# A change to a kernel

A Trainium2 kernel in raw Bass. Each change is traced through the code before it is run; then its result is given, and at the end why.

## The inputs

From the reference program:

~~~python
D_MODEL = 1024
BATCH = 1
SEQ = 512
DEPTH = 1
CHUNK = 64
MEM_LEN = 256
MIX_DIM = D_MODEL
GLA_HEADS = 4
GLA_DV = MIX_DIM // 2 // GLA_HEADS
GLA_DK = GLA_DV // 2
GLA_GATE_RANK = 16
GLA_TAU = 16.0
SB_HEADS = 8
SB_HD = MIX_DIM // 2 // SB_HEADS
SB_BLOCK = 128
MEM_HEADS = 4
MEM_HD = D_MODEL // MEM_HEADS
N_EXPERTS = 32
TOP_K = 4
D_EXPERT = D_MODEL
SWIGLU_LIMIT = 7.0
SWIGLU_ALPHA = 1.702
EXPERT_BLOCK = 128
EPS = 1e-5
Q_G = GLA_HEADS * GLA_DK
V_G = GLA_HEADS * GLA_DV
SB_W = SB_HEADS * SB_HD
IN_SPLITS = (Q_G, Q_G, V_G, GLA_GATE_RANK, V_G, SB_W, SB_W, SB_W)
IN_DIM = sum(IN_SPLITS)
IN_OFFSETS = tuple(int(v) for v in np.cumsum(IN_SPLITS)[:-1])
kernel_name = "hybrid_gla_stickbreak_moe_block"
_drawn_inputs = setup_inputs
def setup_inputs(seed: int = 0) -> dict:
    key = jax.random.key(seed)
    ks = jax.random.split(key, 24)
    def nrm(k, shape, scale):
        return jax.random.normal(k, shape, jnp.float32) * scale
    def gain(k, shape):
        return 1.0 + 0.05 * jax.random.normal(k, shape, jnp.float32)
    L = DEPTH
    return {
        'x': nrm(ks[0], (BATCH, SEQ, D_MODEL), 1.0),
        'mem': nrm(ks[1], (BATCH, MEM_LEN, D_MODEL), 1.0),
        'g_mix': gain(ks[2], (L, D_MODEL)),
        'w_in': nrm(ks[3], (L, D_MODEL, IN_DIM), D_MODEL ** -0.5),
        'w_gla_gate': nrm(ks[4], (L, GLA_GATE_RANK, Q_G), GLA_GATE_RANK ** -0.5),
        'b_gla_gate': nrm(ks[5], (L, Q_G), 0.5),
        'g_gla_head': gain(ks[6], (L, GLA_DV)),
        'w_out': nrm(ks[7], (L, MIX_DIM, D_MODEL), MIX_DIM ** -0.5),
        'g_mem_q': gain(ks[8], (L, D_MODEL)),
        'g_mem_kv': gain(ks[9], (L, D_MODEL)),
        'w_mq': nrm(ks[10], (L, D_MODEL, MEM_HEADS * MEM_HD), D_MODEL ** -0.5),
        'w_mk': nrm(ks[11], (L, D_MODEL, MEM_HEADS * MEM_HD), D_MODEL ** -0.5),
        'w_mv': nrm(ks[12], (L, D_MODEL, MEM_HEADS * MEM_HD), D_MODEL ** -0.5),
        'w_mo': nrm(ks[13], (L, MEM_HEADS * MEM_HD, D_MODEL), (MEM_HEADS * MEM_HD) ** -0.5),
        'g_ffn': gain(ks[14], (L, D_MODEL)),
        'w_router': nrm(ks[15], (L, D_MODEL, N_EXPERTS), D_MODEL ** -0.5),
        'b_router': nrm(ks[16], (L, N_EXPERTS), 0.01),
        'w_gu': nrm(ks[17], (L, N_EXPERTS, D_MODEL, 2 * D_EXPERT), D_MODEL ** -0.5),
        'b_gu': nrm(ks[18], (L, N_EXPERTS, 2 * D_EXPERT), 0.02),
        'w_down': nrm(ks[19], (L, N_EXPERTS, D_EXPERT, D_MODEL), D_EXPERT ** -0.5),
        'b_down': nrm(ks[20], (L, N_EXPERTS, D_MODEL), 0.02),
        'g_final': gain(ks[21], (D_MODEL,)),
    }
def setup_inputs(seed=0):
    import zlib
    import numpy as np
    out = dict(_drawn_inputs(seed))
    spreads = {}
    factors = {'b_gu': 5.846, 'b_down': 6.682}
    for name, (base, spread) in spreads.items():
        noise = np.random.default_rng([zlib.crc32(name.encode()), seed]).standard_normal(out[name].shape)
        drawn = base * np.exp(spread * noise) if base else spread * noise
        out[name] = __import__('jax').numpy.asarray(drawn.astype(out[name].dtype))
    for name, factor in factors.items():
        out[name] = (out[name] * factor).astype(out[name].dtype)
    return out
~~~

## The kernel

This version passes the check below. Parts that the changes do not touch are left out, as marked.

~~~python
from contextlib import ExitStack
import numpy as np
import concourse.bass as bass
from concourse import mybir
F32 = mybir.dt.float32
F32R = mybir.dt.float32r
I32 = mybir.dt.int32
U32 = mybir.dt.uint32
ALU = mybir.AluOpType
ACT = mybir.ActivationFunctionType
AX = mybir.AxisListType
P = 128
T = 512
TT = T // P
D = 1024
KT = D // P
M = 256
MT_ = M // P
# ... lines 19 to 24 left out
E = 32
K = 4
C = 80
CS = 64
CX = 32
CP = CS + CX
STATIC = 2
BIG = 16
BASE_PAIRS = (E - STATIC) // 2
OVER_BLOCKS = (T - CS) // CS
MORE = 32
# ... lines 36 to 42 stand in the diff
class Banks:
    def __init__(self):
        self.names, self.bank, self.taker, self.before = [], {}, {}, {}
        self.last, self.next = {}, 0
    def add(self, name, taker, pool=tuple(range(8))):
        b = pool[self.next % len(pool)]
        self.next += 1
        self.before[name] = self.last.get(b)
        self.last[b] = name
        self.names.append(name)
        self.bank[name], self.taker[name] = b, taker
# ... lines 54 to 101 left out
        for half in range(2):
# ... lines 103 to 129 left out
SB_SEG = [(0, 0, 0), (1, 0, 512), (2, 0, 896), (2, 256, 1152)]
SB_COLS = 1280
def build(nc, x, mem, g_mix, w_in, w_gla_gate, b_gla_gate, g_gla_head, w_out, g_mem_q, g_mem_kv,
          w_mq, w_mk, w_mv, w_mo, g_ffn, w_router, b_router, w_gu, b_gu, w_down, b_down, g_final,
# ... lines 134 to 140 stand in the diff
        def sem(name):
            return ctx.enter_context(nc.semaphore(name))
        ring = sb("ring", [P, 6, 4096])
        scratch = ring[:, 4:6, :].rearrange("p a b -> p (a b)")
        x_at = nc.sbuf_base
        ring_at = x_at - 4 * 6 * 4096
        X = sb("X", [P, TT, D])
        a_at = nc.sbuf_base
        A = sb("A", [P, 4096])
        h_at = nc.sbuf_base
        H = sb("H", [P, KT, T])
# ... lines 152 to 155 left out
        vg_at = nc.sbuf_base
        VGb = sb("VGb", [P, 2048])
        RGb = sb("RGb", [P, 2048])
        STb = sb("STb", [P, 2048])
# ... lines 160 to 166 stand in the diff
        neg_tri = sb("neg_tri", [P, P])
        neg_ones = sb("neg_ones", [P, P])
        chunk_after = sb("chunk_after", [P, P])
        before = sb("before", [P, P])
# ... lines 171 to 202 left out
        vm = STb[:, :].rearrange("p (i d) -> p i d", i=MT_)
# ... lines 204 to 211 left out
        pick_rank = QGb[:, 544:560]
# ... lines 213 to 220 left out
        pad_row = QGb[:, 972:973]
        neg_slot = QGb[:, 973:974]
        b_rt = QGb[:, 976:1008]
# ... lines 224 to 230 stand in the diff
        gates_T = STb[P - E:P, 1536:2048]
        bias_rows = H[P - E:P, 6:8, :].rearrange("p a b -> p (a b)")
        no_rows = H[0:P - E, 6:8, :].rearrange("p a b -> p (a b)")
# ... lines 234 to 250 left out
        pick_slot = QGb[:, 744:760]
        pick_has = QGb[:, 760:776]
# ... lines 253 to 275 stand in the diff
        gl_rows = [A[:, 0:1536], VGb[:, 0:1536]]
        gate_t = [A[:, 1536:2304], RGb[:, 0:768]]
# ... lines 278 to 285 stand in the diff
        scratch_r = ring_r[:, 4:6, :].rearrange("p a b -> p (a b)")
        sb_hi = [scratch_r[:, 2560 * b:2560 * b + SB_COLS] for b in range(2)]
        sb_lo = [scratch_r[:, 2560 * b + SB_COLS:2560 * b + 2 * SB_COLS] for b in range(2)]
        neg_tri_r = nc.alloc_sbuf_tensor_at("neg_tri_r", [P, P], F32R, offset=tri_at)
# ... lines 290 to 297 left out
        km_hi = nc.alloc_sbuf_tensor_at("km_hi", [P, KT, M], F32R, offset=vg_at + 8192)
        km_lo = nc.alloc_sbuf_tensor_at("km_lo", [P, KT, M], F32R, offset=v_at)
        vm_hi = nc.alloc_sbuf_tensor_at("vm_hi", [P, MT_, D], F32R, offset=vg_at)
        vm_lo = nc.alloc_sbuf_tensor_at("vm_lo", [P, MT_, D], F32R, offset=vg_at + 16384)
# ... lines 302 to 311 stand in the diff
        s_const = sem("constants_built")
        s_x = [sem(f"x_tile_loaded_{i}") for i in range(TT)]
# ... lines 314 to 330 left out
        s_gfin = sem("g_final_loaded")
# ... lines 332 to 366 left out
        s_pthi = sem("turned_probs_hi_ready")
# ... lines 368 to 375 stand in the diff
        s_picks = sem("picks_ready")
        s_gatee = sem("gates_by_expert_ready")
        s_upto = sem("pick_counts_summed")
        s_onehot = sem("tile_pick_onehots_ready")
# ... lines 380 to 401 left out
        s_yhi = sem("item_y_hi_ready")
# ... lines 403 to 412 stand in the diff
        s_xfin = sem("last_item_rows_added")
# ... lines 414 to 416 left out
        class Chain:
            def __init__(self, engine, semaphore):
                self.engine, self.sem, self.n = engine, semaphore, 0
            def inc(self, ins):
                self.n += 1
                ins.then_inc(self.sem, 1)
            def wait(self):
                self.engine.wait_ge(self.sem, self.n)
            def link(self, ins):
                self.inc(ins)
                self.wait()
        def wait_filled(eng, name):
            eng.wait_ge(s_full, plan.filled(name))
# ... lines 430 to 498 left out
        def _(sp):
            for part in range(4):
                ks = slice(2 * part, 2 * part + 2)
                sp.dma_start(xT[:, ks, :], x_t[:, ks, :]).then_inc(s_xT[part], 16)
                sp.dma_start(slot(0)[:, ks, :], w_q[:, ks, :]).then_inc(s_q[part] if part < 3 else s_w[0], 16)
            for n, (s, src, after) in enumerate(LOADS):
                if n == X_AGAIN:
                    for i in range(TT):
                        wait_filled(sp, ("rg", 3))
                        sp.dma_start(X[:, i, :], x[0, i * P:(i + 1) * P, :]).then_inc(s_x[i], 16)
                if after is not None:
                    wait_filled(sp, after)
                if n == 0:
                    continue
                if n == 1:
                    for u in range(2):
                        ks = slice(4 * u, 4 * u + 4)
                        sp.dma_start(slot(s)[:, ks, :], src[:, ks, :]).then_inc(s_w[s] if u else s_khalf, 16)
                    for i in range(TT):
                        sp.dma_start(x_first[:, i, :], x[0, i * P:(i + 1) * P, :]).then_inc(s_x[i], 16)
                    continue
                if n == 2:
                    sp.dma_start(w_glr[:, :, :], cols(w_in, GLR, 16)).then_inc(s_small, 16)
                    sp.dma_start(w_gate[0:16, :], w_gla_gate[0, :, :]).then_inc(s_small, 16)
                    sp.dma_start(w_gate[16:32, :], w_gla_gate[0, :, :]).then_inc(s_small, 16)
                    sp.dma_start(w_gate[32:33, :], b_gla_gate[0:1, :]).then_inc(s_small, 16)
                sp.dma_start(slot(s), src).then_inc(s_w[s], 16)
                if n == 2:
                    sp.dma_start(bguT[:, :, :], b_gu_t).then_inc(s_bgu, 16)
            def load_gu(e, c):
# ... lines 529 to 537 stand in the diff
            for i in range(TT):
                sp.wait_ge(s_xn, TT + i + 1)
                sp.dma_start(rows_dram[i * P:(i + 1) * P, :], xn[:, i, :]).then_inc(s_rowsout, 16)
            for c in range(2):
                wait_filled(sp, SLOT_FREED[c // 2])
                load_down(0, c)
            sp.wait_ge(s_xrow, 16)
            wait_filled(sp, SLOT_FREED[1])
# ... lines 546 to 552 stand in the diff
            sp.wait_ge(s_items, 1)
            pairs = sp.value_load(pairs_less_1_i[0:1, 0:1], min_val=BASE_PAIRS - 1, max_val=MAX_PAIRS - 1) + 1
            def item(t):
                return sp.value_load(item_expert[0:1, bass.ds(t, 1)], min_val=0, max_val=E - 1)
            def load_item_gu(t, e):
                for c in range(4):
                    sp.wait_ge(s_gused, 4 * t - 4 + c + 1)
                    load_gu(e, c)
            def load_item_down(t, e):
                for c in range(4):
                    sp.wait_ge(s_dused, 4 * t - 4 + c + 1)
                    load_down(e, c)
            with sp.Fori(1, pairs + 1) as i:
                load_item_gu(2 * i, item(2 * i))
                load_item_down(2 * i - 1, item(2 * i - 1))
                load_item_gu(2 * i + 1, item(2 * i + 1))
# ... lines 569 to 580 stand in the diff
            sp.wait_ge(s_out, 16 * len(FINAL))
        @block.tensor
        def _(pe):
            mm = nc.tensor.matmul
# ... lines 585 to 665 left out
            def fill(g):
# ... lines 667 to 736 left out
            def sb_seg(h, i, skip=0):
                bk, col, _ = SB_SEG[i]
                n = T - (i + skip) * P
                return psum[:, 3 * (h % 2) + bk, col + skip * P:col + skip * P + n]
            def sb_scores(p):
                for i in range(TT):
                    for u in range(2):
                        r = 64 * u
                        last = mm(sb_seg(u, i), lhsT=ksT[r:r + 64, p, i * P:(i + 1) * P],
                                  rhs=qsT[r:r + 64, p, i * P:T], start=SB_SEG[i][1] == 0, stop=True,
                                  skip_group_check=True)
                last.then_inc(s_sbz, 1)
            def sb_suffix(h):
                pe.wait_ge(s_sblo, h + 1)
                for part in (sb_hi[h % 2], sb_lo[h % 2]):
                    for i in range(TT):
                        for i2 in range(i, TT):
                            o = SB_SEG[i2][2]
                            last = mm(sb_seg(h, i, i2 - i), lhsT=(neg_tri_r if i2 == i else neg_ones_r)[:, :],
                                      rhs=part[:, o:o + T - i2 * P], start=False, stop=True,
                                      skip_group_check=True)
                last.then_inc(s_sbsuf, 1)
            def sb_out(p):
                b = begin(("av", p))
                pe.wait_ge(s_sbam, 2 * p + 2)
                for i in range(TT):
                    o = SB_SEG[i][2]
                    for u in range(2):
                        r, c = 64 * u, (2 * p + u) * 64
                        last = mm(b[r:r + 64, i * P:T], lhsT=vs[:, i, c:c + 64],
                                  rhs=sb_w[u][:, o:o + T - i * P], start=i == 0, stop=i == TT - 1,
                                  skip_group_check=True)
# ... lines 769 to 789 left out
            def out_part(i, f, first, last):
                for j, (a, b) in enumerate(((0, 0), (0, 1), (1, 0))):
                    ins = mm(bank(("y1", i, 0)), lhsT=(MIX_lo if a else H_hi)[:, f, i * P:(i + 1) * P],
                             rhs=chunk_part("out0", b)[:, f, :], start=first and j == 0, stop=last and j == 2,
                             skip_group_check=True)
# ... lines 795 to 930 left out
            def route_table(i):
                b = begin(("table",)) if i == 0 else bank(("table",))
                if i == TT - 1:
# ... lines 934 to 940 stand in the diff
            def route_gates():
                b = begin(("tgate",))
                for i in range(TT):
                    if i % 2 == 0:
# ... lines 945 to 951 stand in the diff
                i = step[1]
# ... lines 953 to 984 left out
            SET = ((3, 4, 5), (0, 1, 2))
            Y = 5
            SPREAD = ((6, 7), (3, 4), (6, 7), (6, 7))
            LAST_BANKS = ((0, 1), (3, 4), (6, 7), (5, 2))
            LAST_Y = 2
            def x_transpose(t, b, big):
                n = C if big else CS
                per = 4 if big else KT
                for k in range(KT):
                    last = nc.tensor.transpose(psum[:, SET[b][k // per], (k % per) * n:(k % per + 1) * n],
                                               x_rows[0:n, k * P:(k + 1) * P], ident[0:n, 0:n])
# ... lines 996 to 1018 stand in the diff
                for k2 in range(2):
# ... lines 1020 to 1038 left out
            def gate_lin(t, b, big, more=True, spreads=False, bias=False, extras=None):
# ... lines 1040 to 1043 left out
                for c in range(4):
# ... lines 1045 to 1047 left out
                    def before_last():
                        if not spreads:
                            return
                        if c == 0 and big:
                            pe.wait_ge(s_yrow, extras)
                        if c == 2:
# ... lines 1054 to 1058 left out
                            pe.wait_ge(s_radd, 2 * t - 5)
                        if c == 3:
                            pe.wait_ge(s_radd, 2 * t - 3)
# ... lines 1062 to 1094 left out
            def down_main(b, c, w, to=Y, before_half=no_wait):
# ... lines 1096 to 1113 left out
            def down(t, b, big, extra_to=SET[1][2], spreads=False):
                def tile_free():
                    if spreads:
                        pe.wait_ge(s_radd, 2 * t)
# ... lines 1118 to 1139 left out
            rows_transpose(0, 0, True)
            gate_lin(1, 1, True)
# ... lines 1142 to 1148 stand in the diff
            wait_emptied(pe, ("gatesT",))
            down(0, 0, True, extra_to=SPREAD[0][0])
# ... lines 1151 to 1153 left out
            pairs = pe.value_load(pairs_less_1_i[0:1, 0:1], min_val=BASE_PAIRS - 1, max_val=MAX_PAIRS - 1) + 1
# ... lines 1155 to 1178 left out
            def tile_free():
                pe.wait_ge(s_radd, 2 * t)
# ... lines 1181 to 1188 left out
            def tiles_free():
                pe.wait_ge(s_radd, 2 * t + 1)
# ... lines 1191 to 1203 left out
        def _(act):
# ... lines 1205 to 1208 left out
            def took(name, ins):
                assert plan.taker[name] == "act"
                ch_took[0] += 1
                assert plan.emptied(name) == ch_took[0], name
                ins.then_inc(s_act_took, 1)
# ... lines 1214 to 1267 left out
            def fill(g):
# ... lines 1269 to 1413 left out
            for hp in range(2):
                for i in range(TT):
                    act.wait_ge(s_smax, TT * hp + i + 1)
                    b = bank(("sc", i, hp))
                    for u in range(2):
                        h = 2 * hp + u
                        c = 4 * i + h
                        ins = go(probs[:, i, h, :], b[:, u * 256:(u + 1) * 256], ACT.Exp,
                                 bias=neg_max[:, c:c + 1], accum_out=row_sum[:, c:c + 1])
# ... lines 1423 to 1526 left out
        def _(dve):
# ... lines 1528 to 1530 left out
            def took(name, ins):
                assert plan.taker[name] == "dve"
                n_took[0] += 1
                assert plan.emptied(name) == n_took[0], name
                ins.then_inc(s_dve_took, 1)
# ... lines 1536 to 1619 left out
            def fill(g):
# ... lines 1621 to 1846 left out
            def over_picks(a, n):
                return a.unsqueeze(2).broadcast_to([P, K, n])
            def choose(i):
# ... lines 1850 to 1863 left out
                v.tensor_single_scalar(neg_v0[:, i:i + 1], top_v[:, i, 0:1], -1.0, ALU.mult).then_inc(s_negv, 1)
# ... lines 1865 to 1880 left out
            def sum_gates(i):
                tile = slice(K * i, K * i + K)
                ch.wait()
                v.reduce_sum(gate_e[:, i, :], pick_rhs[:, tile, 2 * E:3 * E].rearrange("p k e -> p e k"), AX.X)\
                    .then_inc(s_gatee, 1)
            def rank(i):
                tile = slice(K * i, K * i + K)
                wait_filled(dve, ("rk", i))
                ch.wait()
                took(("rk", i), v.tensor_tensor(oh_rank, onehot[:, tile, :],
                                                bank(("rk", i))[:, 0:E].unsqueeze(1).broadcast_to([P, K, E]),
# ... lines 1892 to 1899 stand in the diff
            h3_out(0)
# ... lines 1901 to 1915 left out
            choose(3)
# ... lines 1917 to 1924 stand in the diff
            def first_rows(ins):
                ins.then_inc(s_first, 1)
# ... lines 1927 to 1941 stand in the diff
            wait_filled(dve, ("count",))
            took(("count",), v.tensor_copy(count, bank(("count",))[:, 0:E]))
# ... lines 1944 to 1948 left out
            def overflow():
# ... lines 1950 to 1974 left out
                for n in range(5):
                    a, o = sums[n % 2], 16 - 2 ** n
                    to = sums[(n + 1) % 2][:, 16:48] if n < 4 else over_upto
# ... lines 1978 to 2005 left out
            def overflow_rows():
                ch.wait()
# ... lines 2008 to 2010 left out
                for i in range(TT):
                    tile = slice(K * i, K * i + K)
                    ch.inc(v.tensor_scalar(over_rhs[:, tile, MORE:2 * MORE], in_more[:, tile, :],
                                           tok_less[:, i:i + 1], None, ALU.mult))
# ... lines 2015 to 2029 stand in the diff
            dve.sem_inc(s_radd, 1)
# ... lines 2031 to 2033 left out
                def link(self, ins):
                    self.n += 1
                    ins.then_inc(s_mstep, 1)
                    dve.wait_ge(s_mstep, STEPS * self.t + self.n)
                def finish(self):
                    assert self.n == STEPS
            BANK = (3, 0)
            def xT_out(t, b, big):
                dve.wait_ge(s_xt, t + 1)
                if not isinstance(t, int) or t > 1:
# ... lines 2044 to 2053 stand in the diff
                    ins = v.tensor_tensor(xs[b][:, :, 0:CS], psum[:, BANK[b], :].rearrange("p (k c) -> p k c", k=KT),
                                          gains.broadcast_to([P, KT, CS]), ALU.mult)
# ... lines 2056 to 2058 left out
            def column(t):
                return dve.value_load(item_col[0:1, bass.ds(t, 1)], min_val=0, max_val=COLS - 1)
# ... lines 2061 to 2063 left out
            def add_bias(b, u, to, big):
                bias = bias_col[b][:, 8 * u:8 * u + 8].rearrange("p (h b) -> p b h", h=2).unsqueeze(3)
# ... lines 2066 to 2068 left out
                if big:
                    turned = psum[:, BANK[b] + 2, :].rearrange("p (b u h c) -> p u b h c", b=4, u=2, h=2)
# ... lines 2071 to 2075 left out
            def activate(st, t, b, big):
# ... lines 2077 to 2084 left out
                add_bias(b, 1, lin, big).then_inc(s_ltt, 1)
# ... lines 2086 to 2089 left out
                v.scalar_tensor_tensor(gate, lin, 1.0, gate, ALU.add, ALU.mult).then_inc(s_sact, 1)
            def slot_tokens(b):
                for h in range(2):
                    at = slice(h * CS, h * CS + CS)
# ... lines 2094 to 2109 stand in the diff
                    at = slice(h * CS, h * CS + CS)
                    half = h if b == 0 else 1 - h
                    ins = v.scalar_tensor_tensor(y_lo[at, half, :], psum[at, bank, :], gate_col[b][at, :],
                                                 y_hi[at, half, :].bitcast(F32), ALU.mult, ALU.subtract)
                ins.then_inc(s_ylo, 1)
            SPREAD_AT = (6, 3, 6, 6)
            def add_tile(t, i):
                dve.wait_ge(s_rsc, 2 * t + i + 1)
                banks = psum[:, SPREAD_AT[i]:SPREAD_AT[i] + 2, :].rearrange("p a b -> p (a b)")
                v.tensor_tensor(X[:, i, :], X[:, i, :], banks, ALU.add)\
                    .then_inc(s_radd, 1)
# ... lines 2121 to 2131 stand in the diff
            xT_out(1, 1, True)
            dve.wait_ge(s_bgu, 16)
# ... lines 2134 to 2139 left out
            pairs = dve.value_load(pairs_less_1_i[0:1, 0:1], min_val=BASE_PAIRS - 1, max_val=MAX_PAIRS - 1) + 1
            xT_out(2, 0, False)
            overflow_out()
# ... lines 2143 to 2157 stand in the diff
                return t
            def pair(i):
# ... lines 2160 to 2165 left out
                y_out(t, 0, False)
                columns(st, t + 1, 1, expert(t + 1), column(t + 1))
# ... lines 2168 to 2173 stand in the diff
            xT_out(2 * pairs + 1, 1, False)
            t = small(pairs)
# ... lines 2176 to 2178 left out
            columns(st, t + 1, 1, expert(t + 1), column(t + 1))
            activate(st, t + 1, 1, False)
            st.finish()
# ... lines 2182 to 2197 stand in the diff
                o = half * 512
                dve.wait_ge(s_lastp, n + 1)
                v.tensor_tensor(X[:, i, o:o + 512], X[:, i, o:o + 512], psum[:, bank, :], ALU.add).then_inc(s_xfin, 1)
            def final_rows(n):
                i, a, b = FINAL[n]
                dve.wait_ge(s_fss, i + 1)
                v.scalar_tensor_tensor(xn[:, i, a:b], X[:, i, a:b], rstd[:, i:i + 1], g_fin[:, a:b], ALU.mult,
                                       ALU.mult).then_inc(s_fout, 1)
            for n in range(6):
                add_last(n)
            dve.wait_ge(s_gfin, 16)
# ... lines 2209 to 2214 left out
        def _(pool):
# ... lines 2216 to 2226 left out
            ch.wait()
            def keep(tile, cmp, cm, step, base=0):
                ch.inc(g.affine_select(out=tile, in_=tile, compare_op=cmp, fill=0.0, base=base,
                                       pattern=[[step, P]], channel_multiplier=cm))
# ... lines 2231 to 2234 left out
            ch.wait()
# ... lines 2236 to 2239 left out
            def mask(buf):
                for i in range(TT):
                    o = SB_SEG[i][2]
                    ins = g.affine_select(out=buf[:, o:o + P], in_=buf[:, o:o + P], compare_op=ALU.is_gt,
                                          fill=0.0, base=0, pattern=[[1, P]], channel_multiplier=-1)
# ... lines 2245 to 2252 left out
            for p in range(PAIRS):
                for h in (2 * p, 2 * p + 1):
                    pool.wait_ge(s_sba, h + 1)
                    mask(sb_w[h % 2]).then_inc(s_sbam, 1)
# ... lines 2257 to 2271 stand in the diff
            ch.inc(g.iota(item_col[:, E:COLS], pattern=[[1, MORE]], base=E, channel_multiplier=0))
# ... lines 2273 to 2285 stand in the diff
                pool.wait_ge(s_xt, t)
                g.tensor_copy(gather_idx[0:slots, :], src_row[0:slots, bass.ds(col, 1)]).then_inc(s_gidx, 1)
                pool.wait_ge(s_rowsout, 16 * TT)
                pool.wait_ge(s_gidx, t - 1)
                g.indirect_dma_start(out=x_rows[0:slots, :], out_offset=None, in_=rows_dram[:, :],
# ... lines 2291 to 2304 stand in the diff
            ch.link(g.memset(x_rows, 0.0))
# ... lines 2306 to 2310 left out
            rows_in(2, column(2), CS)
# ... lines 2312 to 2328 stand in the diff
def kernel(**inputs):
# ... lines 2330 to 2352 left out
~~~

## The check

Each version is built for the chip and then run in the instruction-level simulator with its race detector on. The run must end, and the outputs must be finite and agree with the reference within bounds. A version can fail by a data race, a semaphore race, a deadlock, NaN or inf, wrong values, a read of memory that it has not written, or a refusal by the build. The simulator fills memory that was never written with NaN and refuses most reads of bytes that still belong to an earlier tile.

## Change 1, to the kernel above

~~~diff
--- before.py
+++ after.py
@@ -36,7 +36,6 @@
 MAX_ITEMS = E + MORE
 MAX_PAIRS = (MAX_ITEMS - STATIC) // 2
 COLS = MAX_ITEMS
-PADS = C
 LIMIT = 7.0
 ALPHA = 1.702
 QG, KG, VG, GLR, RG, QS, KS, VS = 0, 256, 512, 1024, 1040, 1552, 2064, 2576
@@ -134,7 +133,6 @@
           x_t, w_q, gain_cols, b_gu_t, out):
     plan = plan_banks()
     rows_dram = nc.dram_tensor("rows_scratch", [T, D], F32).ap()
-    acc_dram = nc.dram_tensor("acc_scratch", [T + PADS, D], F32).ap()
     with ExitStack() as ctx:
         def sb(name, shape, dt=F32):
             return ctx.enter_context(nc.sbuf_tensor(name, shape, dt))
@@ -160,7 +158,6 @@
         q_at = nc.sbuf_base
         QGb = sb("QGb", [P, 1024])
         KDb = sb("KDb", [P, 1024])
-        tab_at = nc.sbuf_base
         w_glr_r = sb("w_glr_split", [P, KT, 32], F32R)
         ident = sb("ident", [P, P])
         tri_at = nc.sbuf_base
@@ -224,7 +221,7 @@
         h3T = [RGb[:, 1024 * b:1024 * b + 1024].rearrange("p (k t) -> p k t", k=KT) for b in range(2)]
         pick_rhs = STb[:, 0:16 * 3 * E].rearrange("p (n c) -> p n c", n=16)
         onehot = pick_rhs[:, :, 0:E]
-        in_slot = [a[:, 384 * b:384 * b + K * C].rearrange("p (n c) -> p n c", n=K)
+        in_slot = [a[:, K * CP * b:K * CP * (b + 1)].rearrange("p (n c) -> p n c", n=K)
                    for a in (VSb, RGb) for b in range(2)]
         oh_rank = VSb[:, 768:896].rearrange("p (n e) -> p n e", n=K)
         gate_e = VSb[:, 896:1024].rearrange("p (i e) -> p i e", i=TT)
@@ -253,23 +250,22 @@
         pick_cap = QGb[:, 776:792]
         pick_past = QGb[:, 792:808]
         oh_over = RGb[:, 1536:2048].rearrange("p (n e) -> p n e", n=16)
-        over_slot = RGb[:, 0:16 * C].rearrange("p (n c) -> p n c", n=16)
-        acc_f = KDb[0:C, COLS:2 * COLS]
-        extra_row = KDb[0:C - CS, 2 * COLS:3 * COLS].bitcast(I32)
-        src_row = KDb[0:C, 3 * COLS:4 * COLS].bitcast(I32)
+        over_slot = RGb[:, 0:16 * CP].rearrange("p (n c) -> p n c", n=16)
+        acc_f = KDb[0:CP, COLS:2 * COLS]
+        src_row = KDb[0:CP, 3 * COLS:4 * COLS].bitcast(I32)
         item_expert = KDb[:, 320:320 + MAX_ITEMS].bitcast(I32)
         item_col = KDb[:, 384:384 + MAX_ITEMS].bitcast(I32)
         pairs_less_1_i = KDb[:, 448:449].bitcast(I32)
         gather_idx = KDb[0:C, 449:450].bitcast(I32)
-        scatter_idx = KDb[0:C - CS, 450:451].bitcast(I32)
-        col_row = [KDb[:, 600 + 4 * n:604 + 4 * n] for n in range(2)]
-        gate_col, tok_col, extra_gate = [[a[:, n:n + 1] for a in col_row] for n in range(3)]
+        second_copy = KDb[:, 450:451]
+        col_row = [KDb[:, 600 + 5 * n:605 + 5 * n] for n in range(2)]
+        gate_col, tok_col, extra_gate, extra_gate_2, extra_tok = [[a[:, n:n + 1] for a in col_row] for n in range(5)]
+        tab = KDb[:, 616:616 + 5 * COLS].rearrange("p (e q) -> p e q", e=COLS)
         bias_col = [KDb[:, 456 + 16 * n:472 + 16 * n] for n in range(2)]
-        iota_c = KDb[:, 488:488 + C]
-        bonus = KDb[:, 568:600]
+        iota_c = KDb[:, 488:488 + CP]
+        bonus = KDb[:, 944:976]
         x_rows = H[0:C, 0:2, :].rearrange("p a b -> p (a b)")
-        y_extra = H[0:C - CS, 2:4, :].rearrange("p a b -> p (a b)")
-        g_fin = H[:, 4:6, :].rearrange("p a b -> p (a b)")
+        g_fin = ring[:, 4, 0:D]
         fl = MIX[:, :, :].rearrange("p a b -> p (a b)")
         xs = [fl[:, KT * CP * n:KT * CP * (n + 1)].rearrange("p (k c) -> p k c", k=KT) for n in range(2)]
         over_rhs = fl[:, 2 * KT * CP:2 * KT * CP + 16 * 3 * MORE].rearrange("p (n c) -> p n c", n=16)
@@ -278,8 +274,6 @@
         lin_t = [A[:, 2304:3072], RGb[:, 768:1536]]
         sig_t = [A[:, 3072:3840], STb[:, 0:768]]
         iota_tok = VGb[:, 1536:2048]
-        no_sums = KDb[:, 0:D]
-        sums_at_end = [gu_half for s in (4, 5) for gu_half in (ring[:, s, 0:D], ring[:, s, 2 * D:3 * D])]
         bias_gates = STb[:, 1536:2048]
         bias_rhs = H[:, 6:8, :].rearrange("p a b -> p (a b)")
         ring_r = nc.alloc_sbuf_tensor_at("ring_split", [P, 6, 4096], F32R, offset=ring_at)
@@ -302,10 +296,13 @@
         pT_hi = scratch_r[:, 4096:8192].rearrange("p (h m t) -> p h m t", h=MEM_HEADS, m=MT_)
         pT_lo = nc.alloc_sbuf_tensor_at("pT_lo", [P, MEM_HEADS, MT_, T], F32R, offset=a_at)
         mT_lo = nc.alloc_sbuf_tensor_at("mT_lo", [P, KT, M], F32R, offset=q_at)
-        tab = nc.alloc_sbuf_tensor_at("slot_table", [P, COLS, 4], F32, offset=tab_at)
         y_hi, y_lo, slot_tok = [nc.alloc_sbuf_tensor_at(name, [P, 2, 512], F32R, offset=at)
                                 for name, at in (("y_hi", v_at), ("y_lo", v_at + 4096),
                                                  ("slot_tok", mix_at + 4 * 1536))]
+        y_ex, slot_ex, y_ex_first, slot_ex_first = [
+            nc.alloc_sbuf_tensor_at(name, [P, T], F32R, offset=h_at + 2048 * (2 + n))
+            for n, name in enumerate(("y_ex", "slot_ex", "y_ex_first", "slot_ex_first"))]
+        y_ex_hi = nc.alloc_sbuf_tensor_at("y_ex_hi", [P, 256], F32R, offset=a_at + 4 * 3840)
         psum = ctx.enter_context(nc.psum_tensor("psum", [P, 8, 512], F32))
         def bank(name):
             return psum[:, plan.bank[name], :]
@@ -368,8 +365,6 @@
         s_smax = sem("score_max_ready")
         s_prob = sem("probs_normalized")
         s_rowsout = sem("rows_stored")
-        s_accinit = sem("extra_sums_zeroed")
-        s_zero = sem("zero_rows_built")
         s_x2b = sem("residual_with_bias_ready")
         s_negv = sem("top_value_negated")
         s_gexp = sem("gate_exp_ready")
@@ -403,10 +398,9 @@
         s_ylo = sem("item_y_lo_ready")
         s_oh = sem("item_slot_tokens_ready")
         s_yrow = sem("extra_y_rows_ready")
+        s_yexhi = sem("extra_y_second_copies_hi_ready")
         s_rsc = sem("token_tile_spread")
         s_radd = sem("token_tile_added")
-        s_sidx = sem("scatter_index_ready")
-        s_scat = sem("extra_rows_added")
         s_mstep = sem("item_dve_step")
         s_toki = sem("token_numbers_built")
         s_lastp = sem("last_item_rows_spread")
@@ -529,9 +523,6 @@
                 sp.dma_start(gu_w(c), gu_rows(e, c)).then_inc(s_m[4 + c], 16)
             def load_down(e, c):
                 sp.dma_start(down_w(c), down_rows(e, c)).then_inc(s_m[c], 16)
-            sp.wait_ge(s_zero, 1)
-            for i in range(TT):
-                sp.dma_start(acc_dram[i * P:(i + 1) * P, :], no_sums).then_inc(s_accinit, 16)
             for c in range(4):
                 wait_filled(sp, SLOT_FREED[GU_SLOT[c]])
                 load_gu(0, c)
@@ -546,7 +537,6 @@
             for c in range(2, 4):
                 load_down(0, c)
             sp.dma_start(bias_rows, b_down[0]).then_inc(s_bd, 16)
-            sp.dma_start(g_fin, g_final.rearrange("(a d) -> a d", a=1).broadcast_to([P, D])).then_inc(s_gfin, 16)
             for c in range(4):
                 sp.wait_ge(s_gused, c + 1)
                 load_gu(1, c)
@@ -569,12 +559,9 @@
                 load_item_down(2 * i, item(2 * i))
             d = item(2 * pairs + 1)
             for c in range(4):
-                if c == 2:
-                    sp.wait_ge(s_scat, 16 * pairs + 16)
-                    for i in range(TT):
-                        sp.dma_start(sums_at_end[i], acc_dram[i * P:(i + 1) * P, :]).then_inc(s_x[i], 16)
                 sp.wait_ge(s_gused, 8 * pairs + 4 + c + 1)
                 sp.dma_start(last_down_w(c), down_rows(d, c)).then_inc(s_m[4 + c], 16)
+            sp.dma_start(g_fin, g_final.rearrange("(a d) -> a d", a=1).broadcast_to([P, D])).then_inc(s_gfin, 16)
             for n, (i, a, b) in enumerate(FINAL):
                 sp.wait_ge(s_fout, n + 1)
                 sp.dma_start(out[0, i * P:(i + 1) * P, a:b], xn[:, i, a:b]).then_inc(s_out, 16)
@@ -934,7 +921,7 @@
                     keep_clock(5)
                 pe.wait_ge(s_onehot, i + 1)
                 for k in range(K):
-                    last = mm(b[0:C, 0:2 * E], lhsT=in_slot[i][:, k, :], rhs=pick_rhs[:, K * i + k, 0:2 * E],
+                    last = mm(b[0:CP, 0:2 * E], lhsT=in_slot[i][:, k, :], rhs=pick_rhs[:, K * i + k, 0:2 * E],
                               start=i == 0 and k == 0, stop=i == TT - 1 and k == K - 1)
                 if i == TT - 1:
                     done(last)
@@ -945,7 +932,7 @@
                         keep_clock(5)
                     pe.wait_ge(s_gatee, i + 1)
                     for k in range(K):
-                        last = mm(b[0:C, 0:E], lhsT=in_slot[i][:, k, :], rhs=pick_rhs[:, K * i + k, 2 * E:3 * E],
+                        last = mm(b[0:CP, 0:E], lhsT=in_slot[i][:, k, :], rhs=pick_rhs[:, K * i + k, 2 * E:3 * E],
                                   start=i == 0 and k == 0, stop=i == TT - 1 and k == K - 1)
                 done(last)
             def route(step):
@@ -996,23 +983,31 @@
                 last.then_inc(s_xt, 1)
             def no_wait():
                 pass
-            def spread_half(i, half, bank, stop=True):
+            def spread_half(i, half, bank):
                 for term, y in enumerate((y_hi, y_lo)):
                     last = mm(psum[:, bank, :], lhsT=slot_tok[:, half, i * P:(i + 1) * P], rhs=y[:, half, :],
-                              start=term == 0, stop=stop and term == 1)
+                              start=term == 0, stop=term == 1)
                 return last
-            def spread_tile(i, stop=True):
+            def spread_tile(i):
                 for half in range(2):
-                    last = spread_half(i, half, SPREAD[i][half], stop)
+                    spread_half(i, half, SPREAD[i][half])
+            def spread_extra(i, slots, y):
+                for half in range(2):
+                    at = slice(half * CS, half * CS + CS)
+                    last = mm(psum[:, SPREAD[i][half], :], lhsT=slots[at, i * P:(i + 1) * P], rhs=y[at, :],
+                              start=False, stop=True, skip_group_check=True)
                 return last
             def spread_bias(i):
                 for half in range(2):
                     last = mm(psum[:, SPREAD[i][half], :], lhsT=bias_gates[:, i * P:(i + 1) * P],
-                              rhs=bias_rhs[:, half * 512:half * 512 + 512], start=False, stop=True)
+                              rhs=bias_rhs[:, half * 512:half * 512 + 512], start=False, stop=True,
+                              skip_group_check=True)
                 return last
             def spread(i, bias):
-                last = spread_tile(i, stop=not bias)
+                spread_tile(i)
+                last = spread_extra(i, slot_ex, y_ex)
                 if bias:
+                    spread_extra(i, slot_ex_first, y_ex_first)
                     last = spread_bias(i)
                 last.then_inc(s_rsc, 1)
             def gate_lin_main(b, c, before_last=no_wait, before_second=no_wait):
@@ -1142,7 +1137,7 @@
             x_transpose(2, 0, False)
             pe.wait_ge(s_over, 1)
             for n in range(16):
-                last = mm(psum[0:C, SET[0][1], 0:3 * MORE], lhsT=over_slot[:, n, :], rhs=over_rhs[:, n, :],
+                last = mm(psum[0:CP, SET[0][1], 0:3 * MORE], lhsT=over_slot[:, n, :], rhs=over_rhs[:, n, :],
                           start=n == 0, stop=n == 15)
             last.then_inc(s_overt, 1)
             wait_emptied(pe, ("tgate",))
@@ -1892,8 +1887,8 @@
                                                 ALU.mult))
                 dve.wait_ge(s_dve_took, n_took[0])
                 ch.link(v.reduce_sum(pick_rank[:, tile], oh_rank, AX.X))
-                v.tensor_tensor(in_slot[i], iota_c.unsqueeze(1).broadcast_to([P, K, C]),
-                                over_picks(pick_rank[:, tile], C), ALU.is_equal).then_inc(s_onehot, 1)
+                v.tensor_tensor(in_slot[i], iota_c.unsqueeze(1).broadcast_to([P, K, CP]),
+                                over_picks(pick_rank[:, tile], CP), ALU.is_equal).then_inc(s_onehot, 1)
             for i in range(TT):
                 add_residual("y2", i, 0)
             add_residual("y2", 0, 1)
@@ -1917,8 +1912,8 @@
             rank(3)
             def rows_out(b, at, num, ready):
                 dst = slice(at, at + num)
-                occ, row = (b[0:C, q * num:(q + 1) * num] for q in range(2))
-                ch.link(v.tensor_scalar(acc_f[:, dst], occ, neg_slot[0:C, :], pad_row[0:C, :], ALU.mult, ALU.add))
+                occ, row = (b[0:CP, q * num:(q + 1) * num] for q in range(2))
+                ch.link(v.tensor_scalar(acc_f[:, dst], occ, neg_slot[0:CP, :], pad_row[0:CP, :], ALU.mult, ALU.add))
                 ready(v.tensor_tensor(src_row[:, dst], acc_f[:, dst], row, ALU.add))
                 ch.link(v.tensor_tensor(acc_f[:, dst], acc_f[:, dst], row, ALU.add))
                 return dst
@@ -1927,15 +1922,22 @@
             wait_filled(dve, ("table",))
             ch.wait()
             dst = rows_out(bank(("table",)), 0, E, first_rows)
-            took(("table",), v.tensor_copy(extra_row[:, dst], acc_f[CS:C, dst]))
+            def column_of(at, num, dst, q):
+                return tab[at:at + num, dst, q:q + 1].rearrange("p e o -> p (e o)")
             def tokens_out(dst):
                 for h in range(2):
-                    ch.inc(v.tensor_copy(tab[h * CS:h * CS + CS, dst, 1:2].rearrange("p e o -> p (e o)"), acc_f[0:CS, dst]))
+                    ch.inc(v.tensor_copy(column_of(h * CS, CS, dst, 1), acc_f[0:CS, dst]))
+                for q in range(3):
+                    ch.inc(v.tensor_copy(column_of(q * CX, CX, dst, 4), acc_f[CS:CP, dst]))
+                return v.tensor_copy(column_of(3 * CX, CX, dst, 4), acc_f[CS:CP, dst])
             def gates_of(b, dst):
-                for h in range(2):
-                    ch.inc(v.tensor_copy(tab[h * CS:h * CS + CS, dst, 0:1].rearrange("p e o -> p (e o)"), b[0:CS, :]))
-                return v.tensor_copy(tab[0:C - CS, dst, 2:3].rearrange("p e o -> p (e o)"), b[CS:C, :])
-            tokens_out(dst)
+                for q in range(4):
+                    ch.inc(v.tensor_copy(column_of(q * CX, CX, dst, 2), b[CS:CP, :]))
+                    ch.inc(v.tensor_scalar(column_of(q * CX, CX, dst, 3), b[CS:CP, :], second_copy[0:CX, :], None,
+                                           ALU.mult))
+                ch.inc(v.tensor_copy(column_of(0, CS, dst, 0), b[0:CS, :]))
+                return v.tensor_copy(column_of(CS, CS, dst, 0), b[0:CS, :])
+            took(("table",), tokens_out(dst))
             for i in (2, 3):
                 weigh(i)
                 sum_gates(i)
@@ -2015,15 +2017,14 @@
                 ch.inc(v.tensor_tensor(over_rhs[:, :, 2 * MORE:3 * MORE], in_more,
                                        gate4.rearrange("p i k -> p (i k)").unsqueeze(2)
                                        .broadcast_to([P, 16, MORE]), ALU.mult))
-                v.tensor_tensor(over_slot, iota_c.unsqueeze(1).broadcast_to([P, 16, C]),
-                                pick_slot.unsqueeze(2).broadcast_to([P, 16, C]), ALU.is_equal)\
+                v.tensor_tensor(over_slot, iota_c.unsqueeze(1).broadcast_to([P, 16, CP]),
+                                pick_slot.unsqueeze(2).broadcast_to([P, 16, CP]), ALU.is_equal)\
                     .then_inc(s_over, 1)
             def overflow_out():
                 dve.wait_ge(s_overt, 1)
                 b = psum[:, 4, :]
                 dst = rows_out(b, E, MORE, ch.inc)
-                ch.inc(v.tensor_copy(extra_row[:, dst], acc_f[CS:C, dst]))
-                tokens_out(dst)
+                ch.inc(tokens_out(dst))
                 ch.link(gates_of(b[:, 2 * MORE:3 * MORE], dst))
                 dve.sem_inc(s_overdone, 1)
             STEPS = 5
@@ -2044,10 +2045,12 @@
                     dve.wait_ge(s_gused, 4 * t - 4)
                 gains = gcols[:, 3 * KT:4 * KT].unsqueeze(2)
                 if big:
+                    turned = [psum[:, BANK[b] + u, 0:4 * C].rearrange("p (k c) -> p k c", k=4) for u in range(2)]
                     for u in range(2):
-                        ins = v.tensor_tensor(xs[b][:, 4 * u:4 * u + 4, 0:C],
-                                              psum[:, BANK[b] + u, 0:4 * C].rearrange("p (k c) -> p k c", k=4),
-                                              gains[:, 4 * u:4 * u + 4, :].broadcast_to([P, 4, C]), ALU.mult)
+                        v.tensor_tensor(xs[b][:, 4 * u:4 * u + 4, 0:C], turned[u],
+                                        gains[:, 4 * u:4 * u + 4, :].broadcast_to([P, 4, C]), ALU.mult)
+                        ins = v.tensor_tensor(xs[b][:, 4 * u:4 * u + 4, C:CP], turned[u][:, :, CS:C],
+                                              gains[:, 4 * u:4 * u + 4, :].broadcast_to([P, 4, C - CS]), ALU.mult)
                         if isinstance(t, int) and t == 0 and u == 0:
                             ins.then_inc(s_xhalf, 1)
                 else:
@@ -2094,16 +2097,19 @@
                     ins = v.tensor_scalar(slot_tok[at, h if b == 0 else 1 - h, :], iota_tok[at, :], tok_col[b][at, :], None,
                                           ALU.is_equal)
                 ins.then_inc(s_oh, 1)
-            def y_out(t, b, big, bank=5, extra=2):
+            def slot_tokens_extra(b, to):
+                return v.tensor_scalar(to[:, :], iota_tok, extra_tok[b], None, ALU.is_equal)
+            def y_out(t, b, big, bank=5, extra=2, extras=None, y_ex=y_ex):
                 if big:
                     dve.wait_ge(s_dused, 4 * t + 4)
-                    if not isinstance(t, int):
-                        dve.wait_ge(s_scat, 8 * t + 8)
-                    elif t > 0:
-                        dve.wait_ge(s_scat, 16 * t)
+                    v.tensor_scalar(y_ex_hi[:, :], psum[:, extra, 0:256], extra_gate_2[b], None, ALU.mult)\
+                        .then_inc(s_yexhi, 1)
+                    dve.wait_ge(s_yexhi, extras)
                     for q in range(4):
-                        ins = v.tensor_scalar(y_extra[:, q * 256:q * 256 + 256], psum[CX * q:CX * q + C - CS, extra, 0:256],
-                                              extra_gate[b][0:C - CS, :], None, ALU.mult)
+                        at = slice(CX * q, CX * q + CX)
+                        ins = v.scalar_tensor_tensor(y_ex[at, (q % 2) * 256:(q % 2) * 256 + 256],
+                                                     psum[at, extra, 0:256], extra_gate[b][at, :],
+                                                     y_ex_hi[at, :].bitcast(F32), ALU.mult, ALU.subtract)
                     ins.then_inc(s_yrow, 1)
                 dve.wait_ge(s_yhi, t + 1)
                 for h in range(2):
@@ -2121,11 +2127,10 @@
             def add_tiles(t):
                 for i in range(3):
                     add_tile(t, i)
-            for b in range(2):
-                ch.inc(v.memset(xs[b][:, :, C:CP], 0.0))
-            ch.wait()
             xT_out(0, 0, True)
             v.memset(no_rows, 0.0)
+            v.memset(y_ex[:, :], 0.0)
+            v.memset(y_ex_first[:, :], 0.0)
             ch.link(v.memset(no_gates, 0.0))
             gates_out()
             overflow()
@@ -2143,15 +2148,17 @@
             st = Steps(1)
             columns(st, 1, 1, 1, 1)
             dve.wait_ge(s_toki, 1)
-            y_out(0, 0, True, extra=6)
+            y_out(0, 0, True, extra=6, extras=1, y_ex=y_ex_first)
             activate(st, 1, 1, True)
             st.finish()
             slot_tokens(0)
+            slot_tokens_extra(0, slot_ex_first)
+            slot_tokens_extra(1, slot_ex)
             slot_tokens(1)
             def small(i):
                 t = 2 * i
                 st = Steps(t)
-                y_out(t - 1, 1, True)
+                y_out(t - 1, 1, True, extras=i + 1)
                 columns(st, t, 0, expert(t), column(t))
                 activate(st, t, 0, False)
                 st.finish()
@@ -2168,6 +2175,7 @@
                 activate(st, t + 1, 1, True)
                 st.finish()
                 slot_tokens(0)
+                slot_tokens_extra(1, slot_ex)
                 slot_tokens(1)
             with dve.Fori(1, pairs) as i:
                 pair(i)
@@ -2182,16 +2190,12 @@
             slot_tokens(0)
             slot_tokens(1)
             y_out(t, 0, False)
-            for i in range(TT):
-                dve.wait_ge(s_x[i], 48)
-                dve.wait_ge(s_radd, 2 * t + 1)
-                v.tensor_tensor(X[:, i, :], X[:, i, :], sums_at_end[i], ALU.add).then_inc(s_radd, 1)
             for half in range(2):
                 dve.wait_ge(s_yhi, t + 2 + half)
                 at = slice((1 - half) * CS, (2 - half) * CS)
                 v.scalar_tensor_tensor(y_lo[at, half, :], psum[at, 2, :], gate_col[1][at, :],
                                        y_hi[at, half, :].bitcast(F32), ALU.mult, ALU.subtract).then_inc(s_ylo, 1)
-            dve.wait_ge(s_radd, 2 * t + 5)
+            dve.wait_ge(s_radd, 2 * t + 1)
             def add_last(n):
                 i, half = LAST_ORDER[n]
                 bank = ((0, 1), (3, 4), (6, 7), (5, 2))[i][half]
@@ -2257,15 +2261,14 @@
                 for h in (2 * p + 2, 2 * p + 3):
                     if h < SB_HEADS:
                         mask_softplus(h)
-            wait_filled(pool, ("vm", 1, 1))
-            g.memset(no_sums, 0.0).then_inc(s_zero, 1)
             wait_filled(pool, ("y2", 0, 0))
-            pool.wait_ge(s_accinit, 16 * TT)
             ch.inc(g.memset(tab[:, :, :], 0.0))
             imp = dict(allow_small_or_imprecise_dtypes=True)
             ch.inc(g.iota(iota_e, pattern=[[1, E]], base=0, channel_multiplier=0, **imp))
             ch.inc(g.iota(iota_o, pattern=[[1, 32]], base=0, channel_multiplier=0, **imp))
-            ch.inc(g.iota(iota_c, pattern=[[1, C]], base=0, channel_multiplier=0, **imp))
+            ch.inc(g.iota(iota_c[:, 0:C], pattern=[[1, C]], base=0, channel_multiplier=0, **imp))
+            ch.inc(g.iota(iota_c[:, C:CP], pattern=[[1, CP - C]], base=CS, channel_multiplier=0, **imp))
+            ch.inc(g.memset(second_copy, 1.0))
             ch.inc(g.iota(tok_less, pattern=[[P, TT]], base=-T, channel_multiplier=1, **imp))
             ch.inc(g.iota(pad_row, pattern=[[0, 1]], base=T, channel_multiplier=1, **imp))
             ch.inc(g.iota(bonus, pattern=[[-1, E]], base=E, channel_multiplier=0, **imp))
@@ -2273,13 +2276,15 @@
             ch.wait()
             ch.inc(g.memset(bonus[:, 0:1], 2.0 ** 17))
             ch.inc(g.memset(bonus[:, 1:2], 2.0 ** 16))
+            ch.inc(g.affine_select(out=second_copy, in_=second_copy, compare_op=ALU.is_ge, fill=0.0,
+                                   base=CS - C, pattern=[[0, 1]], channel_multiplier=1))
             ch.link(g.iota(neg_slot, pattern=[[0, 1]], base=0, channel_multiplier=-1, **imp))
             pool.sem_inc(s_const, 1)
             def first_gather(t):
                 if t > 0:
                     pool.wait_ge(s_xt, t)
                 g.indirect_dma_start(out=x_rows, out_offset=None, in_=rows_dram[:, :],
-                                     in_offset=bass.IndirectOffsetOnAxis(src_row[:, t:t + 1], 0),
+                                     in_offset=bass.IndirectOffsetOnAxis(src_row[0:C, t:t + 1], 0),
                                      bounds_check=T - 1, oob_is_err=False)\
                     .then_inc(s_xrow, 16)
             def rows_in(t, col, slots):
@@ -2291,14 +2296,6 @@
                                      in_offset=bass.IndirectOffsetOnAxis(gather_idx[0:slots, :], 0),
                                      bounds_check=T - 1, oob_is_err=False)\
                     .then_inc(s_xrow, 16)
-            def rows_add(n, col):
-                pool.wait_ge(s_yrow, n + 1)
-                g.tensor_copy(scatter_idx, extra_row[:, bass.ds(col, 1)]).then_inc(s_sidx, 1)
-                pool.wait_ge(s_accinit, 16 * TT)
-                pool.wait_ge(s_sidx, n + 1)
-                g.indirect_dma_start(out=acc_dram[:, :],
-                                     out_offset=bass.IndirectOffsetOnAxis(scatter_idx, 0),
-                                     in_=y_extra, in_offset=None, compute_op=ALU.add).then_inc(s_scat, 16)
             def column(t):
                 return pool.value_load(item_col[0:1, bass.ds(t, 1)], min_val=0, max_val=COLS - 1)
             wait_filled(pool, ("y2", 3, 1))
@@ -2312,17 +2309,12 @@
             g.iota(iota_tok, pattern=[[1, T]], base=0, channel_multiplier=0, **imp).then_inc(s_toki, 1)
             pool.wait_ge(s_overdone, 1)
             rows_in(3, column(3), C)
-            rows_add(0, 0)
             rows_in(4, column(4), CS)
-            rows_add(1, 1)
             pairs = pool.value_load(pairs_less_1_i[0:1, 0:1], min_val=BASE_PAIRS - 1, max_val=MAX_PAIRS - 1) + 1
             with pool.Fori(2, pairs) as i:
                 rows_in(2 * i + 1, column(2 * i + 1), C)
                 rows_in(2 * i + 2, column(2 * i + 2), CS)
-                rows_add(i, column(2 * i - 1))
             rows_in(2 * pairs + 1, column(2 * pairs + 1), CS)
-            rows_add(pairs, column(2 * pairs - 1))
-            pool.wait_ge(s_scat, 16 * pairs + 16)
 _INS = ["x", "mem", "g_mix", "w_in", "w_gla_gate", "b_gla_gate", "g_gla_head", "w_out", "g_mem_q",
         "g_mem_kv", "w_mq", "w_mk", "w_mv", "w_mo", "g_ffn", "w_router", "b_router", "w_gu", "b_gu",
         "w_down", "b_down", "g_final"]
~~~

### Trace

1. The hunks, in order.
- Constants and DRAM: `PADS`, `acc_dram`, `tab_at` go.
- `in_slot`, `over_slot`, `acc_f`, `src_row`: width or rows C=80 become CP=96; `extra_row`, `scatter_idx` go.
- `second_copy` KDb 450; `col_row` five wide at 600 and 605; `tab` moves to KDb 616:936; `iota_c` 488:584; `bonus` 944:976.
- `g_fin` moves to `ring[:, 4, 0:D]`. `y_ex`, `slot_ex`, `y_ex_first`, `slot_ex_first` take H rows 2 to 5; `y_ex_hi` takes A 3840:4096.
- Semaphores: `s_accinit`, `s_zero`, `s_sidx`, `s_scat` go; `s_yexhi` comes.
- SP: zeroing, `sums_at_end` loads and the early `g_fin` load go; a late `g_fin` load comes.
- PE: route outputs 96 rows; `spread_extra` added.
- DVE: `rows_out`, `tokens_out`, `gates_of`, `xT_out`, `y_out`, the slot compares, the tail.
- Pool: constants; `rows_add` goes.

2. KDb layout. COLS = 32+32 = 64, so `tab` is 320 columns: 616+320 = 936, below `bonus` at 944. `iota_c` ends at 584, below `col_row` at 600; the second `col_row` ends at 610. `acc_f` 64:128, `src_row` 192:256, tables 320:448, singles 448 to 450, `bias_col` 456:488. No printed name collides. Names in left-out lines cannot be compared.

3. KDb's earlier holder. `mT_lo` at `q_at` spans 8*256*4 = 8192 bytes, which is QGb and KDb. The removed memset waited for `("vm", 1, 1)`. Does the first pool write now come too soon? It follows `wait_filled(pool, ("y2", 0, 0))`, a later PE product that consumes the memory attention, and QGb constants have always been written behind that same wait. PE matmuls complete in program order, as the Trainium skill's TensorE page states, so the earlier reads are over.

4. Copies of the extra slots. `iota_c[:, 0:C]` gives 0..79 and `iota_c[:, C:CP]` starts at 64 and gives 64..79. Thus table rows 80..95 repeat 64..79. For an occupied row, `acc_f` = -p + 512 + p + (token - 512) = token; an empty row gives 512+p, which `iota_tok` 0..511 never matches. `neg_slot` and `pad_row` cover these partitions because their iotas are not cut at 80.

5. `second_copy`: memset 1.0, then after `ch.wait()` the select keeps p-16 >= 0. Partitions 0..15 hold 0, 16..31 hold 1. The closing `ch.link` waits for both before `pool.sem_inc(s_const, 1)`. `gates_of` uses `second_copy[0:CX, :]` in each quadrant, so table column 3 is zero for the first copy and the gate for the second.

6. Arithmetic in `y_out`. `y_ex_hi` = y*gate*second, rounded. First copy: y*gate - 0, rounded to F32R. Second copy: y*gate - rounded(y*gate), the remainder. The sum of both slots restores the value: sign and split agree with the plain `y_lo` form.

7. Does the second copy have a real y? `xT_out` writes `xs[b][:, 4u:4u+4, C:CP]` from `turned[u][:, :, CS:C]`, 16 columns, replacing the memset to zero. Every big trip writes it: t=0, 1, then odd t. The extra matmuls are left out. The 768-wide buffers are 8*96 and the old memset of C:CP existed for a reader, which supports 32-row quadrants; the full-width read of `psum[:, extra, 0:256]` rests on that.

8. `s_xhalf` still attaches to `ins`, the second write of u=0, so it covers both columns sets on a FIFO engine.

9. Quadrants in `y_ex`. q=0: partitions 0:32, columns 0:256; q=1: 32:64, 256:512; q=2: 64:96, 0:256; q=3: 96:128, 256:512. `spread_extra` for half h reads partitions 64h to 64h+63. The unwritten blocks would be foreign data, but `v.memset(y_ex[:, :], 0.0)` and the same for `y_ex_first` come first, and `ch.link` on `no_gates` waits. The slots are repeated by `tokens_out` in all four quadrants of column 4.

10. `s_yexhi` counts. First call: one increment, wait 1. small(1): second, wait i+1 = 2. small(p): increment p+1, wait p+1. In-engine read after write is closed by `dve.wait_ge(s_yexhi, extras)`. `s_yrow` likewise rises p+1 times, as before, so PE's `pe.wait_ge(s_yrow, extras)` is unaltered.

11. Can PE read `slot_ex` or `y_ex` early? DVE order is `slot_tokens(0)`, extra compare(s), `slot_tokens(1)`; the last `s_oh` increment follows the extras. `y_ex` is written before `y_lo`, whose instruction raises `s_ylo`. The PE waits around `spread` are left out, yet needed for `slot_tok` and `y_lo` over the same span.

12. Overwriting: trip i writes `slot_ex` after `slot_tokens(0)`, which already overwrites both halves of `slot_tok` that every preceding spread reads. Hence whatever frees those frees `slot_ex`, since `s_rsc` now sits on the last extra or bias matmul. The next `y_ex` write comes later still in the DVE stream.

13. PSUM accumulation. `spread_half` starts the bank with term 0; the extras and bias use `start=False` and add. Halves go to different banks, row tiles 0 and 64 respectively. Both operands are F32R with K=64 partitions; legal. Group checking is skipped there.

14. H rows 2 to 5. The DVE memsets follow `xT_out(0, 0, True)`, whose `s_xt` wait follows the PE's y2 work. Rows 4:6 formerly received `g_fin` around that phase, and 6:8 receive `no_rows` zeros there. No printed later reader of H's old content remains.

15. `g_fin` in slot 4. The old `sums_at_end[0]` was exactly `ring[:, 4, 0:D]`, loaded after `s_gused` 8p+6 while `last_down_w` data was resident or arriving. The new load follows the wait for 8p+8, hence the region is free of weights. DVE reads it after `dve.wait_ge(s_gfin, 16)`.

16. Could `xn` lie in that slot? `load_gu(0, c)` is issued before the `s_xn` waits and rows are stored, so `xn` can hardly share a gate/up slot.

17. Tail count: `s_radd` starts at 1 and gains 4 per spread, p spreads: 1+4p = 2t+1 for t=2p. The new wait `2 * t + 1` is reached; the four removed adds account for the former 2t+5. The final two items are small, so no extras are owed.

18. Route widths: `in_slot` is 4*96 = 384 wide, ending at 768 where `oh_rank` starts. `over_slot` is 1536 wide, ending where `oh_over` starts. RGb 1280:1536 is newly covered; a left-out temporary there is not visible.

19. `took(("table",), tokens_out(dst))` now marks the bank on a later DVE instruction, after its three reads, and before any other `took`; its order is kept. `columns` is left out; a copy of the whole table row fits five columns.

20. Pool without `rows_add`: `rows_in` keeps its `s_xt` and `s_gidx` waits; none depended on the scatter. `first_gather` takes `src_row[0:C, ...]`, 80 offsets for 80 rows. SP's removed waits guarded only removed transfers.

21. Weighing: no fault on the printed lines. The riskiest new access is PE's read of `y_ex` and `slot_ex`, closed by DVE writing them before the instructions that raise `s_ylo` and the last `s_oh`. Residual risk lies in left-out neighbours of KDb, RGb and A. The forecast is a pass.

Verdict before the run: it passes the check (chance of passing: 80 in 100).

### Result

The version was refused by the build.

~~~text
AssertionError: memset: ap has dtype dt.float32r, which MEMSET cannot write (the compiler back end fails NEFF generation with NCC_IXCG864, an ISA check); memset a float32 bitcast of the access pattern instead, ap.bitcast(dt.float32), which fills it with the constant's float32 bits (a float32r matmul truncates the low 12 mantissa bits of whatever the tile holds)
  line 2342, in kernel: build(nc, *args)
  line 1521, in build: @block.vector
  line 2132, in _: v.memset(y_ex[:, :], 0.0)
~~~

## Trying a fix

The build refuses `v.memset(y_ex[:, :], 0.0)` because a memset cannot write `float32r`. The change allocates `y_ex`, `slot_ex`, `y_ex_first` and `slot_ex_first` in one list with dtype `F32R`, since `spread_extra` uses them as matmul operands. It also adds memsets of `y_ex` and `y_ex_first`; the build stops at the first, and the next line has the same slip. Step 9 relied on these fills without weighing their dtype. They cannot go: `y_out` writes one 256-column block per 32 partitions, while `spread_extra` reads all 512 columns, so the other blocks must be zero. A repair can keep the `F32R` tiles and write zero through a float32 view, as the message advises. The other printed memsets that the change adds, `tab` and `second_copy`, are on float32 tiles.

~~~diff
--- before.py
+++ after.py
@@ -2130,6 +2130,6 @@
             xT_out(0, 0, True)
             v.memset(no_rows, 0.0)
-            v.memset(y_ex[:, :], 0.0)
-            v.memset(y_ex_first[:, :], 0.0)
+            v.memset(y_ex[:, :].bitcast(F32), 0.0)
+            v.memset(y_ex_first[:, :].bitcast(F32), 0.0)
             ch.link(v.memset(no_gates, 0.0))
             gates_out()
~~~

Both fills now have a dtype that memset can write and cover the same bytes; the bits of 0.0 are zero, so truncation by a `float32r` matmul loses nothing. The kernel already uses `.bitcast(F32)` on `y_hi`. No count, wait or address moves. The risk is a second fault behind the refusal: the left-out `columns` copy, neighbours in KDb or RGb, or the ordering of the new H tiles. A pass is more likely than not. Chance of passing: 75 in 100.

The patched version passed the check.

The run confirms that the build now accepts both fills and that the check passes on the whole patched version, which was not run on a chip. The patch cures the fault for the check and gives up nothing: both fills remain, over the same bytes and at the same place. One correction: the change does not add the `tab` memset; `ch.inc(g.memset(tab[:, :, :], 0.0))` is an unchanged line, and the change moves `tab` into `KDb` and widens it from four columns to five.

## Why change 1 failed

The rule comes from the build's message and concerns the instruction together with the dtype of its operand. Other vector instructions may write these tiles: `v.tensor_scalar` and `v.scalar_tensor_tensor` have float32r destinations in the patched version, which passes.

Before the change no printed memset had such a destination. The printed writes of `y_lo` and `slot_tok` are computing instructions, and the removed `y_extra` was a plain view of `H`.

On a chip. The build refuses this version, so no program exists and nothing reaches a chip.

The trace in hindsight. Step 9 went wrong. It used "`v.memset(y_ex[:, :], 0.0)` and the same for `y_ex_first` come first" to close the question of unwritten blocks. It weighed the content and the order of the write, but not whether a memset may have that destination. Step 14 passed the same lines again and looked only at who had held the H rows. Step 13 considered F32R for the matmul operands alone.

The allocation hunk prints `F32R` for all four names in its list, and it belongs next to the memset lines. The code also shows that views matter here: `y_ex_hi[at, :].bitcast(F32)` is spelled out where a float32 operand is meant, while the memsets have no such view.

Step 21 named the reads of `y_ex` and `slot_ex` as the riskiest access and declared no fault on the printed lines. The counts of steps 10 and 17 hold, and the patched version passes with the lines they rest on unchanged.

To carry over. When a change adds a memset, or changes the tile that one writes, look up the dtype in the destination's allocation: a memset cannot write a float32r tile as it stands, even for zero and even where other vector instructions do; a float32 bitcast of the destination, as the message advises, is accepted.
